# A change to a kernel

A Trainium2 kernel in raw Bass. Each change is traced through the code before it is run; then its result is given, and at the end why.

## The inputs

From the reference program:

~~~python
D_MODEL = 2048
BATCH = 1
SEQ = 256
DEPTH = 1
DEC_BATCH = 8
DEC_SEQ = 4
PAST_LEN = 1024
PAGE_SIZE = 128
A_HEADS = 8
A_DQK = 128
A_DV = 256
A_QK_W = A_HEADS * A_DQK
A_V_W = A_HEADS * A_DV
A_CHUNK = 64
GATE_CAP = 15.0
B_HEADS = 16
B_Q_LORA = 512
B_KV_LORA = 512
B_NOPE = 128
B_ROPE = 64
B_QK = B_NOPE + B_ROPE
B_V = 128
ROPE_THETA = 10000.0
Q_BLOCK = 128
ATTN_SCALE = B_QK ** -0.5
D_FF = 5632
CONV_W = 3
EPS = 1e-6
IN_SPLITS = (A_QK_W, A_QK_W, A_V_W, A_V_W, A_HEADS, A_HEADS, B_Q_LORA, B_KV_LORA, B_ROPE, D_MODEL, D_MODEL)
D_IN = sum(IN_SPLITS)
kernel_name = 'hybrid_mlstm_mla_convffn_step'
~~~

The reference program's inputs, by name, type and shape:

~~~text
x_prompt: float32 [1, 256, 2048]
x_sample: float32 [8, 4, 2048]
cache_kv_latent: float32 [1, 80, 128, 512]
cache_k_rope: float32 [1, 80, 128, 64]
state_mlstm_C: float32 [1, 8, 8, 128, 256]
state_mlstm_n: float32 [1, 8, 8, 128]
state_mlstm_m: float32 [1, 8, 8]
state_conv: float32 [1, 8, 2, 11264]
page_table: int32 [8, 8]
g_attn_norm: float32 [1, 2048]
w_in: float32 [1, 2048, 11344]
b_gates: float32 [1, 16]
g_q_a: float32 [1, 512]
w_uq: float32 [1, 512, 16, 192]
g_qk_nope_q: float32 [1, 128]
g_qk_rope_q: float32 [1, 32]
g_kv_a: float32 [1, 512]
w_uk: float32 [1, 512, 16, 128]
w_uv: float32 [1, 512, 16, 128]
g_qk_nope_k: float32 [1, 128]
g_qk_rope_k: float32 [1, 32]
g_mlstm_out: float32 [1, 2048]
w_branch_a: float32 [1, 2048, 2048]
w_branch_b: float32 [1, 2048, 2048]
w_out: float32 [1, 2048, 2048]
g_ffn_norm: float32 [1, 2048]
w_up: float32 [1, 2048, 11264]
w_conv: float32 [1, 3, 11264]
b_conv: float32 [1, 11264]
w_down: float32 [1, 5632, 2048]
~~~

## The kernel

This version passes the check below. Parts that the changes do not touch are left out, as marked.

~~~python
from contextlib import ExitStack
import numpy as np
import concourse.bass as bass
from concourse import mybir
F32 = mybir.dt.float32
F32R = mybir.dt.float32r
I32 = mybir.dt.int32
ALU = mybir.AluOpType
ACT = mybir.ActivationFunctionType
AX = mybir.AxisListType
P = 128
D = 2048
KC = D // P
S_P, NB, S_S = 256, 8, 4
# ... lines 15 to 18 left out
NPG = PAST // PAGE
NPOOL = 80
AH, DQK, DV = 8, 128, 256
BH, QL, KVL, NOPE, ROPE, BV = 16, 512, 512, 128, 64, 128
LC = KVL // P
# ... lines 24 to 42 left out
    def of(self, mul=1, add=0):
        if self.i is None:
            return self.c * mul + add
        return self.i * (self.step * mul) + (self.c * mul + add)
    def div(self, n, add=0, mul=1):
# ... lines 48 to 50 left out
    def mod(self, n):
        return self.c % n
def need(eng, sem, value):
    if isinstance(value, int) and value < 1:
        return
    eng.wait_ge(sem, value)
class Own:
    def __init__(self, sem):
        self.sem, self.count = sem, At(0)
    def step(self, eng, ins):
        ins.then_inc(self.sem, 1)
        self.count = self.count + 1
        eng.wait_ge(self.sem, self.count.of())
# ... lines 64 to 69 left out
def constants():
# ... lines 71 to 97 left out
    put("of_b", (r[:, None] // S_S == b[None, :]) * 1.0)
    put("first_of_b", (r[:, None] == S_S * b[None, :]) * 1.0)
    put("cols_of_b", np.broadcast_to((r[None, None, :] // S_S == b[None, :, None]) * 1.0, (P, NB, N_S)))
    put("pick", np.broadcast_to(np.eye(AH)[:, :, None], (AH, AH, P)))
    st = np.arange(S_S)
    put("new_seen", np.where((r[:, None, None] // S_S == b[None, :, None])
                             & (r[:, None, None] % S_S <= st[None, None, :]), 0, NEG))
# ... lines 105 to 108 left out
    pos[:N_S, 2] = PAST + np.arange(N_S) % S_S
# ... lines 110 to 114 left out
def build(nc, A, O):
    ctx = ExitStack()
    def sb(stack, name, shape, dt=F32):
        return stack.enter_context(nc.sbuf_tensor(name, shape, dt))
    def lasting(name):
        return ctx.enter_context(nc.semaphore(name))
    phase_sems = []
    def sem(name):
        phase_sems.append(nc.alloc_semaphore(name=name))
        return phase_sems[-1]
# ... lines 125 to 134 left out
    with ctx:
        bank = [ctx.enter_context(nc.psum_tensor(f"bank{i}", [P, 512], F32)) for i in range(8)]
# ... lines 137 to 150 left out
        def store(eng, dst, src, add=1):
            n_stored[0] += add
# ... lines 153 to 167 left out
        def w_load(sp, n, view, col, width=P, k0=0, kc=KC):
            need(sp, w_lo, n.of(1, -3))
            slot = stage[:, n.mod(4), :].rearrange("p (k m) -> p k m", m=P)
            src = view[:, k0:k0 + kc, bass.ds(col, width)]
            sp.dma_start(slot[:, 0:kc, 0:width], src).then_inc(w_landed[n.mod(4)], 16)
        def split_hi(act, n, width=P, kc=KC):
# ... lines 174 to 176 left out
            h = ws["hi"][:, n.mod(2), :].rearrange("p (k m) -> p k m", m=P)[:, 0:kc, 0:width]
            act.activation(h, a, ACT.Copy).then_inc(w_hi, 1)
        def split_lo(dve, n, width=P, kc=KC):
            need(dve, w_hi, n.of(1, 1))
            a = stage[:, n.mod(4), :].rearrange("p (k m) -> p k m", m=P)[:, 0:kc, 0:width]
            h = ws["hi"][:, n.mod(2), :].rearrange("p (k m) -> p k m", m=P)[:, 0:kc, 0:width]
            lo = ws["lo"][:, n.mod(2), :].rearrange("p (k m) -> p k m", m=P)[:, 0:kc, 0:width]
            dve.tensor_tensor(lo, a, h.bitcast(F32), ALU.subtract).then_inc(w_lo, 1)
        def block(pe, n, z, xH, xL, width=P, kc=KC, first=True, last=True):
# ... lines 186 to 189 left out
            for k in range(kc):
                hi = ws["hi"][:, n.mod(2), k * P:k * P + width]
                lo = ws["lo"][:, n.mod(2), k * P:k * P + width]
                pe.matmul(out, hi, xH(k), start=first and k == 0, stop=False)
                pe.matmul(out, hi, xL(k), start=False, stop=False)
                mm = pe.matmul(out, lo, xH(k), start=False, stop=last and k == kc - 1)
# ... lines 196 to 198 left out
        with ExitStack() as ph:
            rows = sb(ph, "gain_rows", [60, P])
            rows_zero, rows_in, rows_t = sem("rows_zero"), sem("rows_in"), sem("rows_t")
# ... lines 202 to 212 left out
                @blk.vector
                def _(dve):
                    dve.memset(rows[:], 0.0).then_inc(rows_zero, 1)
                    dve.wait_ge(rows_t, 1)
                    dve.tensor_copy(vec[:], bank[0][:, 0:60])
                @blk.tensor
                def _(pe):
                    pe.wait_ge(cst_in, 16)
                    pe.wait_ge(rows_in, 16 * 11)
                    pe.transpose(bank[0][:, 0:60], rows[:], ident[0:60, 0:60]).then_inc(rows_t, 1)
        kept = ctx.enter_context(ExitStack())
# ... lines 224 to 231 stand in the diff
        cnL = sb(kept, "cnL", [P, LC, P], F32R)
        lat_v = A["cache_kv_latent"][0]
        kr_v = A["cache_k_rope"][0]
        heads = kept.enter_context(ExitStack())
        ckvT = sb(heads, "ckvT", [P, LC, T])
        cqT = sb(heads, "cqT", [P, LC, T])
        zkr = sb(heads, "zkr", [ROPE + 2 * AH, T])
        page_in, uk_in = sem("page_in"), sem("uk_in")
        nm = {x: lasting("nm_" + x) for x in ("sq", "sum", "rt", "r", "y", "hi", "lo")}
        nm_calls = [0]
        def norm_parts(ph, tag):
            return dict(sq=sb(ph, "sq" + tag, [P, 2, T]), r=sb(ph, "r" + tag, [P, T]), y=sb(ph, "y" + tag, [P, 2, T]))
        class Norm:
            def __init__(self, buf, src, nch, gain, psum, H, L):
# ... lines 246 to 249 left out
                self.buf, self.src, self.n, self.gain, self.ps, self.H, self.L = buf, src, nch, gain, psum, H, L
            def add(self, pe, c):
                pe.wait_ge(nm["sq"], self.c0 + c + 1)
                pe.matmul(self.ps[:, 0:T], ones, self.buf["sq"][:, c % 2, :], start=c == 0,
                          stop=c == self.n - 1).then_inc(nm["sum"], 1)
            def tensor(self, pe):
                for c in range(self.n):
                    self.add(pe, c)
            def scalar(self, act, ready=lambda c: None):
# ... lines 259 to 265 left out
                act.activation(self.buf["r"][:], self.ps[:, 0:T], ACT.Sqrt, scale=1.0 / (self.n * P), bias=eps).then_inc(nm["rt"], 1)
                if self.H is not None:
                    for c in range(self.n):
                        act.wait_ge(nm["y"], self.c0 + c + 1)
                        act.activation(self.H[:, c, :], self.buf["y"][:, c % 2, :], ACT.Copy).then_inc(nm["hi"], 1)
            def vector(self, dve):
                dve.wait_ge(nm["rt"], self.k0 + 1)
                dve.reciprocal(self.buf["r"][:], self.buf["r"][:]).then_inc(nm["r"], 1)
                dve.wait_ge(nm["r"], self.k0 + 1)
                for c in range(self.n):
                    if self.H is not None:
                        if c >= 2:
                            dve.wait_ge(nm["lo"], self.lo0() + c - 1)
# ... lines 279 to 281 left out
                    dve.scalar_tensor_tensor(dst, self.src[:, c, :], vec[:, self.gain + c:self.gain + c + 1], self.buf["r"][:],
                                             ALU.mult, ALU.mult).then_inc(nm["y"], 1)
                    if self.H is not None and c >= 1:
                        self.low(dve, c - 1)
                if self.H is not None:
# ... lines 287 to 289 left out
            def low(self, dve, c):
                dve.wait_ge(nm["hi"], self.h0 + c + 1)
                dve.tensor_tensor(self.L[:, c, :], self.buf["y"][:, c % 2, :], self.H[:, c, :].bitcast(F32), ALU.subtract).then_inc(nm["lo"], 1)
        Norm.calls = 0
        splits = [0]
        def norm(buf, src, nch, gain, psum, H=None, L=None):
            x = Norm(buf, src, nch, gain, psum, H, L)
            x.h0 = splits[0]
            if H is not None:
# ... lines 299 to 308 left out
        gates_in = sem("gates_in")
        x_in, x_t, x_copied, x_ready = sem("x_in"), sem("x_t"), sem("x_copied"), sem("x_ready")
        W0 = ROPE + 2 * AH
        with ExitStack() as ph:
            xnH = sb(ph, "xnH_a", [P, KC, T], F32R)
            xnL = sb(ph, "xnL_a", [P, KC, T], F32R)
            ws["hi"] = sb(ph, "w_hi_a", [P, 2, KC * P], F32R)
            ws["lo"] = sb(ph, "w_lo_a", [P, 2, KC * P], F32R)
# ... lines 317 to 322 left out
            with nc.Block() as blk:
                @blk.sync
                def _(sp):
# ... lines 326 to 332 left out
                    sp.wait_ge(nm["lo"], KC)
# ... lines 334 to 337 left out
                def _(pe):
                    pe.wait_ge(x_in, 32)
                    for c in range(KC):
# ... lines 341 to 345 left out
                        if c >= 1:
                            nx.add(pe, c - 1)
                    nx.add(pe, KC - 1)
                    pe.wait_ge(nm["lo"], KC)
# ... lines 350 to 392 left out
        with ExitStack() as ph:
# ... lines 394 to 400 left out
            uq_in = [sem("uq_in0"), sem("uq_in1")]
            (q_mm, q_ev, q_m4, q_dif, q_rot, q_sq, q_ss, q_rt, q_rc, q_nrm, q_t, q_tev, q_zero) = (
                sem("q_" + x) for x in ("mm", "ev", "m4", "dif", "rot", "sq", "ss", "rt", "rc", "nrm", "t", "tev", "zero"))
            c_t, c_ev, c_rot = sem("c_t"), sem("c_ev"), sem("c_rot")
# ... lines 405 to 412 left out
            with nc.Block() as blk:
                @blk.sync
                def _(sp):
                    def load(g):
                        need(sp, q_mm, g.of(1, -1))
                        sp.dma_start(uq[:, g.mod(2)], uq_v[:, :, bass.ds(g.of() * GW, GW)]).then_inc(uq_in[g.mod(2)], 16)
# ... lines 419 to 517 left out
                def _(dve):
                    dve.memset(krg[:], 0.0).then_inc(q_zero, 1)
                    dve.memset(q_tok[:], 0.0).then_inc(q_zero, 1)
                    dve.scalar_tensor_tensor(gq[:, 0:1], vec[:, G_NQ:G_NQ + 1], SCALE, vec[:, G_NK:G_NK + 1], ALU.mult, ALU.mult).then_inc(q_zero, 1)
                    dve.scalar_tensor_tensor(gq[:, 1:2], vec[:, G_RQ:G_RQ + 1], SCALE, vec[:, G_RK:G_RK + 1], ALU.mult, ALU.mult).then_inc(q_zero, 1)
                    dve.wait_ge(c_ev, 2)
                    k1, k2 = krg[:, :, 0:h2], krg[:, :, h2:ROPE]
                    for j, (x, w) in enumerate(((k1, cos), (k2, sin), (k2, cos), (k1, sin))):
                        dve.tensor_tensor(rot[:, j, :, 0, :], x, w, ALU.mult).then_inc(c_rot, 1)
                    dve.wait_ge(c_rot, 4)
                    dve.tensor_tensor(krr[:, :, 0:h2], rot[:, 0, :, 0, :], rot[:, 1, :, 0, :], ALU.subtract).then_inc(q_dif, 1)
                    dve.tensor_tensor(krr[:, :, h2:], rot[:, 2, :, 0, :], rot[:, 3, :, 0, :], ALU.add).then_inc(q_dif, 1)
                    dve.wait_ge(q_dif, 2)
                    cb, sb_ = (x.unsqueeze(2).broadcast_to([P, 3, 2, h2]) for x in (cos, sin))
                    def rotate(g):
# ... lines 533 to 535 left out
                        for j, (x, w) in enumerate(((x1, cb), (x2, sb_), (x2, cb), (x1, sb_))):
                            dve.tensor_tensor(rot[:, j], x, w, ALU.mult).then_inc(q_m4, 1)
                        dve.wait_ge(q_m4, g.of(4, 4))
                        dve.tensor_tensor(x1, rot[:, 0], rot[:, 1], ALU.subtract).then_inc(q_rot, 1)
                        dve.tensor_tensor(x2, rot[:, 2], rot[:, 3], ALU.add).then_inc(q_rot, 1)
                    def scale(g):
                        dve.wait_ge(q_sq, g.of(1, 1))
                        dve.tensor_reduce(rq[:, g.mod(2), :].rearrange("p (t a) -> p t a", a=2), sqq[:], AX.X, ALU.add).then_inc(q_ss, 1)
# ... lines 544 to 547 left out
                        dve.tensor_tensor(q, q, rq[:, g.mod(2), :].unsqueeze(2).broadcast_to([P, 6, BQK]), ALU.mult).then_inc(q_nrm, 1)
# ... lines 549 to 555 left out
        with ExitStack() as ph:
# ... lines 557 to 563 left out
            (k_mm, k_ev, k_sq, k_ss, k_ad, k_rt, k_rc, k_sc, k_sr, k_t, k_tev, k_r2, k_s2) = (
                sem("k_" + x) for x in ("mm", "ev", "sq", "ss", "ad", "rt", "rc", "sc", "sr", "t", "tev", "r2", "s2"))
            u_t, u_ev, u_q, u_qev, u_qhi, u_cn = (sem("u_" + x) for x in ("t", "ev", "q", "qev", "qhi", "cn"))
            UNITS = [(t, g) for t in range(3) for g in range(4)]
            NTU = 8
            with nc.Block() as blk:
# ... lines 570 to 655 left out
                def _(dve):
# ... lines 657 to 665 left out
                    def absorbed(h):
                        dve.wait_ge(u_q, h + 1)
                        q_ = bank[6 + h % 2][:, 0:LC * N_S].rearrange("p (k b s) -> p k b s", k=LC, b=NB)
                        dve.tensor_copy(qlatH[:, :, :, h, :], q_).then_inc(u_qhi, 1)
                        dve.wait_ge(u_qhi, h + 1)
                        dve.tensor_tensor(qlatL[:, :, :, h, :], q_, qlatH[:, :, :, h, :].bitcast(F32), ALU.subtract).then_inc(u_qev, 1)
                    for u, (t, g) in enumerate(UNITS):
# ... lines 673 to 675 left out
                        dve.tensor_reduce(rkp[0:n, u % 2, :], sqk[0:n, u % 2, :].rearrange("p (a d) -> p a d", a=4), AX.X, ALU.add).then_inc(k_ss, 1)
                        dve.wait_ge(k_ss, u + 1)
                        dve.tensor_scalar(rkp[0:n, u % 2, :], rkp[0:n, u % 2, :], ssr2[0:n, t:t + 1], None, ALU.add).then_inc(k_ad, 1)
# ... lines 679 to 681 left out
                        else:
# ... lines 683 to 685 left out
                            dve.tensor_tensor(kk, kk, rkp[:, u % 2, :].unsqueeze(2).broadcast_to([P, 4, NOPE]), ALU.mult).then_inc(k_sc, 1)
                            need(dve, k_t, 2 * (u - 1))
                            dve.tensor_tensor(krh[:, u % 2], krr[:, t, :].unsqueeze(1).broadcast_to([P, 4, ROPE]),
                                              rkp[:, u % 2, :].unsqueeze(2).broadcast_to([P, 4, ROPE]), ALU.mult).then_inc(k_sr, 1)
# ... lines 690 to 692 left out
        with ExitStack() as ph:
# ... lines 694 to 701 left out
            uv_in = sem("uv_in")
            (e_q, e_v, e_vev, e_s, e_sm, e_mx, e_ex, e_rc, e_nm, e_t, e_tev, e_o, e_oev) = (
                sem("e_" + x) for x in ("q", "v", "vev", "s", "sm", "mx", "ex", "rc", "nm", "t", "tev", "o", "oev"))
            e_st = [sem("e_st0"), sem("e_st1")]
            PARTS = ((0, 128), (128, 384))
            seen = C("seen")
            with nc.Block() as blk:
                @blk.sync
                def _(sp):
                    for k in range(LC):
                        sp.dma_start(stage[:, k, :], A["w_uv"][0, k * P:(k + 1) * P].rearrange("c h d -> c (h d)")).then_inc(uv_in, 16)
                    def out(h):
                        sp.wait_ge(e_oev, h.of(1, 1))
                        sp.dma_start(hb_dram[:, bass.ds(h.of(), 1), 0:S_P].rearrange("p o t -> p (o t)"), ho[:, h.mod(2), :]).then_inc(e_st[h.mod(2)], 16)
# ... lines 716 to 721 left out
                def _(pe):
                    def scores(h):
# ... lines 724 to 732 left out
                        for t, (c0, c1) in enumerate(PARTS):
                            keys = slice(0, c1 - c0)
                            pe.matmul(bank[2 + a][:, c0:c1], qh[:, a, t * P:(t + 1) * P],
                                      KT[:, bass.ds(h.of(), 1), keys].rearrange("p o s -> p (o s)"), start=True, stop=False)
                            mm = pe.matmul(bank[2 + a][:, c0:c1], qrh[:, a, t * P:(t + 1) * P],
                                           krT[:, bass.ds(h.of(), 1), keys].rearrange("p o s -> p (o s)"), start=False, stop=True)
# ... lines 739 to 794 left out
                def _(dve):
                    def place(h):
                        a = h.mod(2)
                        need(dve, e_s, h.of(1, -1))
                        dve.tensor_copy(qh[:, a, :], qT[:, bass.ds(h.of(), 1), 0:S_P].rearrange("p o t -> p (o t)")).then_inc(e_q, 1)
                        dve.tensor_copy(qrh[:, a, :], qrT[:, bass.ds(h.of(), 1), 0:S_P].rearrange("p o t -> p (o t)")).then_inc(e_q, 1)
                    def soft(h):
# ... lines 802 to 804 left out
                        dve.tensor_tensor(sm[:, a, :], bank[2 + a][:, 0:3 * P], seen, ALU.add).then_inc(e_sm, 1)
                        dve.wait_ge(e_sm, h.of(1, 1))
                        for t, (c0, c1) in enumerate(PARTS):
                            dve.tensor_reduce(mx[:, a, t:t + 1], sm[:, a, c0:c1], AX.X, ALU.max, negate=True).then_inc(e_mx, 1)
                    def norm_(h):
# ... lines 810 to 813 left out
                        for t, (c0, c1) in enumerate(PARTS):
                            dve.tensor_scalar(sm[:, a, c0:c1], sm[:, a, c0:c1], sums[:, a, t:t + 1], None, ALU.mult).then_inc(e_nm, 1)
# ... lines 816 to 830 left out
        with ExitStack() as ph:
            NJ = NPG + 1
            HQ = BH * S_S
# ... lines 834 to 844 left out
            rk = sb(ph, "rk", [P, 2, NPG, BH])
            sc = sb(ph, "sc_s", [P, 2, NJ, HQ])
            scn = sb(ph, "scn", [N_S, NB, BH, S_S])
            mxp = sb(ph, "mxp", [P, 2, P])
            mxc = sb(ph, "mxc", [HQ, 2])
            mxw = sb(ph, "mxw", [HQ, 2, P])
            psums = sb(ph, "psums", [P, 2, HQ])
            rs = sb(ph, "rs", [HQ, 2])
            ol = sb(ph, "ol", [P, KVL])
            olat = sb(ph, "olat", [P, LC, BH, N_S])
            hs = sb(ph, "hs", [P, BH, N_S])
            krrT = sb(ph, "krrT", [ROPE, P])
            f_in = [[sem(f"f_in{b}_{j}") for j in range(2)] for b in range(2)]
# ... lines 858 to 866 stand in the diff
            def batches(body):
                body(At(0), False, False)
                body(At(1), True, False)
                def middle(i):
                    body(At(0, 2, i), True, False)
                    body(At(1, 2, i), True, False)
                def end():
                    body(At(NB - 2), True, False)
                    body(At(NB - 1), True, True)
                return middle, end
            with nc.Block() as blk:
                @blk.sync
                def _(sp):
                    def load(b, j):
                        v = sp.value_load(page[0:1, bass.ds(b.of(NPG, j), 1)], min_val=0, max_val=NPOOL - 1)
                        dst = latf[:, b.mod(2), j]
                        need(sp, f_o, b.of(NJ, j + 1 - 2 * NJ))
                        sp.dma_start(dst[:, 0:KVL], lat_v[bass.ds(v, 1)].rearrange("o p c -> (o p) c")).then_inc(f_in[b.mod(2)][j // HALF], 16)
                        sp.dma_start(dst[:, KVL:], kr_v[bass.ds(v, 1)].rearrange("o p c -> (o p) c")).then_inc(f_in[b.mod(2)][j // HALF], 16)
# ... lines 886 to 905 left out
                def _(pe):
                    def turn(b, j):
                        if j % HALF == 0:
                            pe.wait_ge(f_in[b.mod(2)][j // HALF], b.div(2, 1, 32 * HALF))
                        need(pe, f_lo, b.of(NPG, j))
                        need(pe, f_rt, b.of(NPG, j))
                        for k in range(LC):
                            pe.transpose(bank[4][:, k * P:(k + 1) * P], latf[:, b.mod(2), j, k * P:(k + 1) * P], ident)
                        pe.transpose(bank[7][0:ROPE, 0:P], latf[:, b.mod(2), j, KVL:], ident).then_inc(f_t, 1)
                    def keys(b, j):
                        a = j % 2
                        pe.wait_ge(f_lo, b.of(NPG, j + 1))
                        for g in range(4):
                            if b.i is None and b.c == 0 and j == 0:
                                pe.wait_ge(uk_lo, g + 1)
                            need(pe, n_sq, b.of(4 * NPG, 4 * j + g - 3))
                            cols = slice(g * GC, (g + 1) * GC)
                            for k in range(LC):
                                h, lo = latH[:, a, k * P:(k + 1) * P], latL[:, a, k * P:(k + 1) * P]
                                pe.matmul(bank[g][:], h, ukH[:, k, cols], start=k == 0, stop=False)
                                pe.matmul(bank[g][:], h, ukL[:, k, cols], start=False, stop=False)
                                mm = pe.matmul(bank[g][:], lo, ukH[:, k, cols], start=False, stop=k == LC - 1)
                            mm.then_inc(n_k, 1)
# ... lines 929 to 952 stand in the diff
                        pe.matmul(ps, krrT[:], qrS[:].rearrange("p h (b s) -> p b h s", b=NB), start=False, stop=True).then_inc(f_sn, 1)
                    def maxima(b):
                        pe.wait_ge(f_mxp, b.of(1, 1))
                        need(pe, f_oev, b.of(1))
                        pe.transpose(bank[6][:, 0:P], mxp[:, b.mod(2), :], ident).then_inc(f_mt, 1)
                    def spread(b):
                        pe.wait_ge(f_mw, b.of(1, 1))
                        pe.matmul(bank[6][:, P:P + HQ], mxw[:, b.mod(2), :], ident[0:HQ, 0:HQ], start=True, stop=True).then_inc(f_mb, 1)
                    def denominators(b):
                        pe.wait_ge(f_ps, b.of(1, 1))
                        pe.matmul(bank[6][0:HQ, 0:1], psums[:, b.mod(2), :], ones[:, 0:1], start=True, stop=True).then_inc(f_sum, 1)
                    def values(b, j0, j1):
# ... lines 965 to 967 left out
                        for j in range(j0, j1):
                            n = P if j < NPG else N_S
                            lat_ = latf[:, a, j, 0:KVL] if j < NPG else c_new[:]
                            pe.matmul(bank[6][0:HQ, :], sc[0:n, a, j, :], lat_, start=j == 0, stop=j == NJ - 1).then_inc(f_o, 1)
# ... lines 972 to 976 left out
                    def batch(b, post, last):
                        for j in range(NPG):
# ... lines 979 to 992 left out
                            if post and j == 5:
                                values(b - 1, 5, NJ)
                            if post and j == 6:
                                turn_out(b - 1)
                    pe.transpose(bank[6][0:ROPE, 0:N_S], krr[0:N_S, 2, :], ident[0:N_S, 0:N_S]).then_inc(f_kt, 1)
                    turn(At(0), 0)
                    pe.wait_ge(f_neg, 1)
# ... lines 1000 to 1007 left out
                    values(At(NB - 1), 0, NJ)
# ... lines 1009 to 1017 left out
                def _(act):
                    def hi(b, j):
                        act.wait_ge(f_t, b.of(NPG, j + 1))
                        need(act, f_s, b.of(NPG, j - 1))
                        act.activation(sqr[:, j % 2, :], latf[:, b.mod(2), j, KVL:], ACT.Square, accum_out=ssr[:, b.mod(2), j:j + 1])
                        act.activation(latH[:, j % 2, :], bank[4][:], ACT.Copy).then_inc(f_hi, 1)
                        act.activation(rT[:, j % 2, :], bank[7][0:ROPE, 0:P], ACT.Copy).then_inc(f_rt, 1)
# ... lines 1025 to 1029 left out
                    def root(b):
                        act.wait_ge(f_ra, b.of(1, 1))
                        act.activation(rk[:, b.mod(2)], rk[:, b.mod(2)], ACT.Sqrt, scale=1.0 / BQK, bias=eps).then_inc(f_rr, 1)
                    def exps(b):
                        a = b.mod(2)
                        act.wait_ge(f_sub, b.of(2, 2))
                        act.activation(sc[:, a, 0:NPG, :], sc[:, a, 0:NPG, :], ACT.Exp).then_inc(f_ex, 1)
                        act.activation(sc[0:N_S, a, NPG, :], sc[0:N_S, a, NPG, :], ACT.Exp).then_inc(f_ex, 1)
                    def batch(b, post, last):
                        for j in range(NPG):
                            if j + 1 < NPG:
                                hi(b, j + 1)
                            elif not last:
                                hi(b + 1, 0)
# ... lines 1044 to 1047 left out
                    act.wait_ge(f_kt, 1)
                    act.wait_ge(f_zero, 3)
                    act.activation(krrT[:, 0:N_S], bank[6][0:ROPE, 0:N_S], ACT.Copy).then_inc(f_neg, 1)
                    hi(At(0), 0)
# ... lines 1052 to 1061 left out
                        act.activation(hs[:, h, :], bank[h % 2][:, 0:N_S], ACT.Copy).then_inc(f_hev, 1)
                @blk.vector
                def _(dve):
                    dve.memset(krrT[:], 0.0).then_inc(f_zero, 1)
                    dve.memset(mxp[:], 0.0).then_inc(f_zero, 1)
                    dve.memset(ol[:], 0.0).then_inc(f_zero, 1)
                    dve.wait_ge(f_zero, 3)
                    def lo(b, j):
                        dve.wait_ge(f_hi, b.of(NPG, j + 1))
                        dve.tensor_tensor(latL[:, j % 2, :], bank[4][:], latH[:, j % 2, :].bitcast(F32), ALU.subtract).then_inc(f_lo, 1)
                    def sums(b, j):
                        for g in range(4):
# ... lines 1074 to 1091 stand in the diff
                        dve.wait_ge(f_m8, b.of(1, 1))
                        dve.wait_ge(f_snc, b.of(1, 1))
                        dve.tensor_tensor(mxp[0:N_S, a, 0:HQ], mxp[0:N_S, a, 0:HQ], sc[0:N_S, a, NPG, :], ALU.max).then_inc(f_mxp, 1)
                    def maxima(b):
                        a = b.mod(2)
                        dve.wait_ge(f_mt, b.of(1, 1))
                        dve.tensor_reduce(mxc[:, a:a + 1], bank[6][0:HQ, 0:P], AX.X, ALU.max).then_inc(f_mc, 1)
                        dve.wait_ge(f_mc, b.of(1, 1))
                        dve.tensor_copy(mxw[:, a, :], mxc[:, a:a + 1].broadcast_to([HQ, P])).then_inc(f_mw, 1)
                    def less(b):
                        a = b.mod(2)
                        dve.wait_ge(f_mb, b.of(1, 1))
                        mb = bank[6][:, P:P + HQ]
                        dve.tensor_tensor(sc[:, a, 0:NPG, :], sc[:, a, 0:NPG, :], mb.unsqueeze(1).broadcast_to([P, NPG, HQ]), ALU.subtract).then_inc(f_sub, 1)
                        dve.tensor_tensor(sc[0:N_S, a, NPG, :], sc[0:N_S, a, NPG, :], mb[0:N_S], ALU.subtract).then_inc(f_sub, 1)
                    def total(b):
                        a = b.mod(2)
                        dve.wait_ge(f_ex, b.of(2, 2))
                        dve.tensor_reduce(psums[:, a, :], sc[:, a, 0:NPG, :].rearrange("p j q -> p q j"), AX.X, ALU.add).then_inc(f_p8, 1)
                        dve.wait_ge(f_p8, b.of(1, 1))
                        dve.tensor_tensor(psums[0:N_S, a, :], psums[0:N_S, a, :], sc[0:N_S, a, NPG, :], ALU.add).then_inc(f_ps, 1)
                    def inverse(b):
                        dve.wait_ge(f_sum, b.of(1, 1))
                        dve.reciprocal(rs[:, b.mod(2):b.mod(2) + 1], bank[6][0:HQ, 0:1]).then_inc(f_rs, 1)
                    def out(b):
                        a = b.mod(2)
                        dve.wait_ge(f_o, b.of(NJ, NJ))
                        dve.wait_ge(f_rs, b.of(1, 1))
                        need(dve, f_ot, b.of(1))
                        dve.tensor_scalar(ol[0:HQ, :], bank[6][0:HQ, :], rs[:, a:a + 1], None, ALU.mult).then_inc(f_ol, 1)
                    def out_turned(b):
                        dve.wait_ge(f_ot, b.of(1, 1))
                        for k in range(LC):
                            ins = dve.tensor_copy(olat[:, k, :, bass.ds(b.of(S_S), S_S)],
                                                  bank[6][:, k * P:k * P + HQ].rearrange("p (h s) -> p h s", s=S_S))
                        ins.then_inc(f_oev, 1)
                    def batch(b, post, last):
                        for j in range(NPG):
                            if j + 1 < NPG:
# ... lines 1131 to 1136 stand in the diff
                            if post and j == 1:
                                less(b - 1)
                            if post and j == 2:
                                total(b - 1)
                            if post and j == 3:
                                inverse(b - 1)
                            if post and j == 5:
                                out(b - 1)
                            if post and j == 6:
                                out_turned(b - 1)
                        scale(b)
                    lo(At(0), 0)
# ... lines 1149 to 1152 left out
                    dve.wait_ge(f_sn, 1)
                    dve.tensor_tensor(scn[:], bank[5][0:N_S, :].rearrange("p (b h s) -> p b h s", b=NB, h=BH),
                                      rk_new[0:N_S].unsqueeze(1).unsqueeze(3).broadcast_to([N_S, NB, BH, S_S]), ALU.mult).then_inc(f_sn1, 1)
                    dve.wait_ge(f_sn1, 1)
                    dve.tensor_tensor(scn[:], scn[:], new_seen.unsqueeze(2).broadcast_to([N_S, NB, BH, S_S]), ALU.add).then_inc(f_scn, 1)
# ... lines 1158 to 1167 left out
        kept.close()
# ... lines 1169 to 1180 left out
        ws["hi"] = sb(ctx, "w_hi_b", [P, 2, KC * P], F32R)
        ws["lo"] = sb(ctx, "w_lo_b", [P, 2, KC * P], F32R)
# ... lines 1183 to 1191 left out
        with ExitStack() as ph:
# ... lines 1193 to 1206 left out
            g_in, g_pe, g_act, g_cp, g_a, g_row, g_red = (sem("g_" + x) for x in ("in", "pe", "act", "cp", "a", "row", "red"))
            vo = dve_own
            with nc.Block() as blk:
                @blk.sync
                def _(sp):
                    sp.dma_start(gb[:], A["b_gates"].broadcast_to([P, 2 * AH])).then_inc(g_in, 16)
                    for s in range(S_S):
                        sp.dma_start(m0s[s:N_S:S_S, :], A["state_mlstm_m"][0]).then_inc(g_in, 16)
# ... lines 1215 to 1221 left out
                    store(sp, O["mlstm_m_s"][0], m_out[0:N_S:S_S, 1, :])
# ... lines 1223 to 1267 left out
                def _(dve):
# ... lines 1269 to 1275 left out
                    dve.tensor_tensor(g3[:], gate_tok[:], gb[:].unsqueeze(1).broadcast_to([P, 3, 2 * AH]), ALU.add).then_inc(g_cp, 1)
# ... lines 1277 to 1281 left out
                    dve.tensor_tensor(ga[:], li[:], nb_[:, 0:3, :], ALU.add).then_inc(g_a, 1)
# ... lines 1283 to 1286 left out
                    for h in range(AH):
# ... lines 1288 to 1293 left out
                        dve.tensor_reduce(Me[:, 0, h:h + 1], row[:, 0:S_P], AX.X, ALU.max).then_inc(g_red, 1)
# ... lines 1295 to 1314 left out
                    dve.tensor_tensor(decm[:], dif[0:N_S, 7, :].unsqueeze(1).broadcast_to([N_S, NB, AH]),
                                      C("first_of_b").unsqueeze(2).broadcast_to([N_S, NB, AH]), ALU.mult).then_inc(g_a, 1)
                    dve.wait_ge(g_pe, 5)
                    dve.tensor_copy(decb[:].rearrange("p b h -> p (b h)"), bank[1][:, 0:NB * AH])
        with ExitStack() as ph:
# ... lines 1320 to 1341 left out
            H = {x: sem("h_" + x) for x in names}
            c_in = [sem("c_in0"), sem("c_in1")]
            c_out = [sem("c_out0"), sem("c_out1")]
            cp_out = [sem("cp_out0"), sem("cp_out1")]
# ... lines 1346 to 1359 left out
            with nc.Block() as blk:
                @blk.sync
                def _(sp):
                    def heads_(h, n, blocks, chain):
# ... lines 1364 to 1367 left out
                        sp.dma_start(Cs[:, a, :, 0:DV], A["state_mlstm_C"][0][:, bass.ds(h.of(), 1)].rearrange("b o d v -> d (b o) v")).then_inc(c_in[a], 16)
# ... lines 1369 to 1381 left out
                def _(pe):
                    def step(h, j):
# ... lines 1384 to 1406 left out
                        if j == 2:
                            pe.wait_ge(H["vc1"], h.of(2, 2))
                            pe.wait_ge(H["sc"], h.of(2, 2))
# ... lines 1410 to 1448 left out
                def _(act):
# ... lines 1450 to 1470 left out
                    def step(h, j):
                        a = h.mod(2)
                        if j == 0:
# ... lines 1474 to 1477 left out
                            act.activation(nmr[:], neg_MT[:], ACT.Copy, scale=ident[0:AH, bass.ds(h.of(), 1)]).then_inc(H["nmr"], 1)
# ... lines 1479 to 1484 left out
                        if j == 2:
                            act.wait_ge(H["num"], h.of(1, 1))
                            need(act, H["dn"], h.of(7))
                            act.activation(dws[:], bank[5][0:N_S, 0:DVE_], ACT.Copy, scale=gws[:, bass.ds(h.of(), 1)]).then_inc(H["ds"], 1)
# ... lines 1489 to 1494 left out
                            act.activation(ssm[:], ssm[:], ACT.Sqrt, scale=1.0 / DV, bias=eps).then_inc(H["rt"], 1)
                        if j == 3:
                            for c in range(2):
                                act.wait_ge(H["y"], h.of(2, c + 1))
                                act.activation(haH[:, bass.ds(h.of(2, c), 1), :].rearrange("p o t -> p (o t)"), yh[:, c, :], ACT.Copy).then_inc(H["H"], 1)
# ... lines 1500 to 1503 left out
                            act.dma_start(O["mlstm_C_p"][0, 0, bass.ds(h.of(), 1)].rearrange("o d v -> (o d) v"), Cp[:, a, 0:DV]).then_inc(cp_out[a], 16)
                            act.activation(n_all[:, bass.ds(h.of(), 1)], Cp[:, a, DV:], ACT.Copy).then_inc(H["nall"], 1)
                        if j == 5:
                            act.wait_ge(H["csu"], h.of(NB, NB))
                            act.dma_start(O["mlstm_C_s"][0][:, bass.ds(h.of(), 1)].rearrange("b o d v -> d (b o) v"), Cs[:, a, :, 0:DV]).then_inc(c_out[a], 16)
# ... lines 1509 to 1521 left out
                def _(pool):
                    def step(h, j):
                        if j == 0:
# ... lines 1525 to 1527 left out
                            pool.tensor_tensor(qm[:], qT_[:, a, S_P:].unsqueeze(1).broadcast_to([P, NB, N_S]),
                                               C("cols_of_b").rearrange("p (b s) -> p b s", b=NB), ALU.mult).then_inc(H["qm"], 1)
                            pool.wait_ge(H["kw"], h.of(3, 3))
                            need(pool, H["cs"], h.of(NB))
                            pool.tensor_tensor(km[:], kw[0:N_S, 2, :].unsqueeze(1).broadcast_to([N_S, NB, DQK]),
                                               C("of_b").unsqueeze(2).broadcast_to([N_S, NB, DQK]), ALU.mult).then_inc(H["km"], 1)
# ... lines 1534 to 1538 left out
                def _(dve):
                    def step(h, j):
                        a = h.mod(2)
                        col = bass.ds(h.of(), 1)
                        if j == 0:
# ... lines 1544 to 1546 left out
                            for t, (q0, n) in enumerate(TILES):
                                dve.tensor_scalar(kw[0:n, t, :], bank[4][0:n, t * P:(t + 1) * P], gwk[0:n, t, col], None, ALU.mult).then_inc(H["kw"], 1)
                            dve.wait_ge(c_in[a], h.div(2, 1, 16))
                            dve.tensor_copy(Cs[:, a, :, DV:].rearrange("p b o -> p (b o)"), nT[:, :, col].rearrange("p b o -> p (b o)")).then_inc(H["nc"], 1)
                        if j == 1:
                            dve.wait_ge(H["nm"], h.of(1, 1))
                            nm_ = bank[6]
                            dve.scalar_tensor_tensor(W[:, 0:S_P], nm_[:, 0:S_P], ga[:, 0, col], seen_t, ALU.add, ALU.min).then_inc(H["w"], 1)
                            dve.scalar_tensor_tensor(W[:, S_P:3 * P], nm_[:, P:S_P], ga[:, 1, col], seen_t[:, 0:P], ALU.add, ALU.min).then_inc(H["w"], 1)
                            dve.scalar_tensor_tensor(W[0:N_S, 3 * P:], nm_[0:N_S, S_P:T], ga[0:N_S, 2, col], seen_t_s, ALU.add, ALU.min).then_inc(H["w"], 1)
                            dve.wait_ge(H["ex"], h.of(2, 2))
                            dve.tensor_tensor(sc_[:, 0:3 * P], bank[5][:, 0:3 * P], W[:, 0:3 * P], ALU.mult).then_inc(H["sc"], 1)
                            dve.tensor_tensor(sc_[0:N_S, 3 * P:], bank[5][0:N_S, 3 * P:3 * P + N_S], W[0:N_S, 3 * P:], ALU.mult).then_inc(H["sc"], 1)
                        if j == 2:
                            dve.wait_ge(H["ds"], h.of(1, 1))
                            dve.tensor_tensor(ns[:], bank[7][0:N_S, 0:DVE_], dws[:], ALU.add).then_inc(H["dn"], 1)
# ... lines 1563 to 1702 left out
        def attention_parts(ph):
            def hi(act):
# ... lines 1705 to 1707 left out
            def lo(dve):
# ... lines 1709 to 2051 left out
~~~

## The check

Each version is built for the chip and then run in the instruction-level simulator with its race detector on. The run must end, and the outputs must be finite and agree with the reference within bounds. A version can fail by a data race, a semaphore race, a deadlock, NaN or inf, wrong values, a read of memory that it has not written, or a refusal by the build. The simulator fills memory that was never written with NaN and refuses most reads of bytes that still belong to an earlier tile. The race detector takes semaphore waits and drains, with what follows from them, as order. Queue order serves between TensorE's matmuls and transposes, except in the row-tile case below; on another engine it does not order a compute instruction's write after an earlier compute instruction's read, whatever the distance. It also counts as data races, when nothing orders them, two engines on one PSUM bank and 32-partition quadrant, reads included; two matmuls from different row tiles of one tiling mode into one bank and quadrant; and two Pool instructions in which different Q7 cores both read or both write the same 16 partitions, the cores being counted from each operand's start partition. A wait on an engine's compute instruction covers its earlier compute instructions. Most reads of SBUF or PSUM bytes last written under another tensor's name are refused, padding included.

## Change 1, to the kernel above

~~~diff
--- before.py
+++ after.py
@@ -224,8 +224,8 @@
         page = sb(kept, "page", [1, NB * NPG], I32)
         c_new = sb(kept, "c_new", [N_S, KVL])
         qrS = sb(kept, "qrS", [ROPE, BH, N_S])
-        qlatH = sb(kept, "qlatH", [P, LC, NB, BH, S_S], F32R)
-        qlatL = sb(kept, "qlatL", [P, LC, NB, BH, S_S], F32R)
+        qlat = sb(kept, "qlat", [P, LC, NB, 2, BH, S_S], F32R)
+        qlatH, qlatL = qlat[:, :, :, 0], qlat[:, :, :, 1]
         krr = sb(kept, "krr", [P, 3, ROPE])
         rk_new = sb(kept, "rk_new", [P, BH])
         cnH = sb(kept, "cnH", [P, LC, P], F32R)
@@ -858,9 +858,9 @@
             uk_land = [sem(f"uk_land{g}") for g in range(4)]
             uk_hi, uk_lo = sem("uk_hi"), sem("uk_lo")
             n_k, n_sq, n_red = (sem("n_" + x) for x in ("k", "sq", "red"))
-            (f_kt, f_neg, f_zero, f_sn, f_sn1, f_scn, f_t, f_hi, f_rt, f_lo, f_s, f_ra, f_rr, f_rc, f_sev, f_snc, f_m8, f_mxp,
+            (f_kt, f_fold, f_neg, f_zero, f_sn, f_sn1, f_scn, f_t, f_hi, f_rt, f_lo, f_s, f_ra, f_rr, f_rc, f_sev, f_snc, f_m8, f_mxp,
              f_mt, f_mc, f_mw, f_mb, f_sub, f_ex, f_p8, f_ps, f_sum, f_o, f_rs, f_ol, f_ot, f_oev, f_h, f_hev) = (
-                sem("f_" + x) for x in ("kt", "neg", "zero", "sn", "sn1", "scn", "t", "hi", "rt", "lo", "s", "ra", "rr", "rc", "sev", "snc",
+                sem("f_" + x) for x in ("kt", "fold", "neg", "zero", "sn", "sn1", "scn", "t", "hi", "rt", "lo", "s", "ra", "rr", "rc", "sev", "snc",
                                         "m8", "mxp", "mt", "mc", "mw", "mb", "sub", "ex", "p8", "ps", "sum", "o", "rs", "ol", "ot", "oev", "h", "hev"))
             new_seen = C("new_seen").rearrange("p (b s) -> p b s", b=NB)
             uk_v = A["w_uk"][0].rearrange("(k p) h d -> p k (h d)", p=P)
@@ -929,24 +929,21 @@
                     def scores(b, j):
                         a = j % 2
                         pe.wait_ge(f_rt, b.of(NPG, j + 1))
-                        if j == 0:
-                            if b.i is None and b.c == 0:
-                                pe.wait_ge(f_scn, 1)
-                            need(pe, f_sev, b.of(1))
-                        ps = bank[5][:, j * HQ:(j + 1) * HQ]
+                        if b.i is None and b.c == 0 and j == 0:
+                            pe.wait_ge(f_scn, 1)
+                        need(pe, f_fold, b.of(NPG, j))
+                        both = bank[5][:, 0:2 * HQ]
+                        ps = both[:, 0:HQ]
                         for k in range(LC):
                             h, lo = latH[:, a, k * P:(k + 1) * P], latL[:, a, k * P:(k + 1) * P]
-                            qh_ = qlatH[:, k, bass.ds(b.of(), 1)].rearrange("p o h s -> p (o h s)")
-                            ql_ = qlatL[:, k, bass.ds(b.of(), 1)].rearrange("p o h s -> p (o h s)")
-                            pe.matmul(ps, h, qh_, start=k == 0, stop=False)
-                            pe.matmul(ps, h, ql_, start=False, stop=False)
-                            pe.matmul(ps, lo, qh_, start=False, stop=False)
+                            pe.matmul(both, h, qlat[:, k, bass.ds(b.of(), 1)].rearrange("p o t h s -> p (o t h s)"), start=k == 0, stop=False)
+                            pe.matmul(ps, lo, qlat[:, k, bass.ds(b.of(), 1), 0].rearrange("p o h s -> p (o h s)"), start=False, stop=False)
                         pe.matmul(ps, rT[:, a, :], qrS[:, :, bass.ds(b.of(S_S), S_S)], start=False, stop=True).then_inc(f_s, 1)
                     def new_scores():
                         ps = bank[5][:]
                         for k in range(LC):
-                            qh_ = qlatH[:, k].rearrange("p b h s -> p (b h s)")
-                            ql_ = qlatL[:, k].rearrange("p b h s -> p (b h s)")
+                            qh_ = qlatH[:, k].rearrange("p b h s -> p b (h s)")
+                            ql_ = qlatL[:, k].rearrange("p b h s -> p b (h s)")
                             pe.matmul(ps, cnH[:, k, :], qh_, start=k == 0, stop=False)
                             pe.matmul(ps, cnH[:, k, :], ql_, start=False, stop=False)
                             pe.matmul(ps, cnL[:, k, :], qh_, start=False, stop=False)
@@ -1074,18 +1071,23 @@
                             dve.wait_ge(n_sq, b.of(4 * NPG, 4 * j + g + 1))
                             dve.tensor_reduce(rk[:, b.mod(2), j, g * 4:g * 4 + 4], sq[:, g % 2, :].rearrange("p (h d) -> p h d", d=NOPE), AX.X,
                                               ALU.add).then_inc(n_red, 1)
+                    def fold(b, j):
+                        if j == 0:
+                            need(dve, f_o, b.of(NJ, -NJ))
+                        dve.wait_ge(f_s, b.of(NPG, j + 1))
+                        both = bank[5][:, 0:2 * HQ].rearrange("p (t q) -> p q t", t=2)
+                        dve.tensor_reduce(sc[:, b.mod(2), j, :], both, AX.X, ALU.add).then_inc(f_fold, 1)
                     def scale(b):
                         a = b.mod(2)
+                        fold(b, NPG - 1)
                         dve.wait_ge(n_red, b.of(4 * NPG, 4 * NPG))
                         dve.tensor_tensor(rk[:, a], rk[:, a], ssr[:, a, :].unsqueeze(2).broadcast_to([P, NPG, BH]), ALU.add).then_inc(f_ra, 1)
                         dve.wait_ge(f_rr, b.of(1, 1))
                         dve.reciprocal(rk[:, a], rk[:, a]).then_inc(f_rc, 1)
                         dve.wait_ge(f_rc, b.of(1, 1))
-                        need(dve, f_o, b.of(NJ, -NJ))
-                        dve.wait_ge(f_s, b.of(NPG, NPG))
-                        dve.tensor_tensor(sc[:, a, 0:NPG, :].rearrange("p j (h s) -> p (j h) s", s=S_S),
-                                          bank[5][:].rearrange("p (x s) -> p x s", s=S_S),
-                                          rk[:, a].rearrange("p j h -> p (j h)").unsqueeze(2).broadcast_to([P, NPG * BH, S_S]), ALU.mult).then_inc(f_sev, 1)
+                        dve.wait_ge(f_fold, b.of(NPG, NPG))
+                        x_ = sc[:, a, 0:NPG, :].rearrange("p j (h s) -> p (j h) s", s=S_S)
+                        dve.tensor_tensor(x_, x_, rk[:, a].rearrange("p j h -> p (j h)").unsqueeze(2).broadcast_to([P, NPG * BH, S_S]), ALU.mult).then_inc(f_sev, 1)
                         dve.tensor_copy(sc[0:N_S, a, NPG, :], scn[:, bass.ds(b.of(), 1)].rearrange("p o h s -> p (o h s)")).then_inc(f_snc, 1)
                         dve.wait_ge(f_sev, b.of(1, 1))
                         dve.tensor_reduce(mxp[:, a, 0:HQ], sc[:, a, 0:NPG, :].rearrange("p j q -> p q j"), AX.X, ALU.max).then_inc(f_m8, 1)
@@ -1131,6 +1133,8 @@
                                 lo(b, j + 1)
                             elif not last:
                                 lo(b + 1, 0)
+                            if j >= 1:
+                                fold(b, j - 1)
                             sums(b, j)
                             if post and j == 0:
                                 maxima(b - 1)
~~~

### Trace

1. The hunks in order.
   - `qlatH` and `qlatL` become views `qlat[:, :, :, 0]` and `qlat[:, :, :, 1]` of one F32R tensor `[P, LC, NB, 2, BH, S_S]`.
   - Semaphore `f_fold` is added to the name tuple and to the string tuple.
   - PE `scores` uses columns 0:128 of bank 5 for every page j, waits on `f_fold`, and drops its `f_sev` wait. One matmul covers both query halves.
   - `new_scores` views become `p b (h s)`.
   - DVE gains `fold(b, j)`, from bank 5 into `sc[:, b%2, j, :]`. `scale` calls `fold(b, 7)` and then multiplies `sc` in place.
   - DVE `batch` calls `fold(b, j - 1)` between `lo` and `sums` for j ≥ 1.

2. Storage and views. Each old tensor held 4·8·16·4 = 2048 words per partition. The new one holds 4096 words, so the sum is unchanged.
   `absorbed(h)` writes `qlatH[:, :, :, h, :]`, now with k step 1024, b step 128 and s step 1, shape [P,4,8,4]. It writes `qlatL[...]` at offset 64 in each b. All 16 values of h together fill both halves under the name `qlat`. The RAW between hi and lo inside `absorbed` still has `dve.wait_ge(u_qhi, h + 1)`. The writes belong to an earlier Block than the reads in `scores`. Closed.

3. Is the `0` view groupable? `qlat[:, k, bass.ds(b.of(), 1), 0]` has shape [P,1,16,4] with the size-1 dim at step 128 while h·s covers 64. The kernel already groups a size-1 dim with a mismatched step: `KT[:, bass.ds(h.of(), 1), keys].rearrange("p o s -> p (o s)")` with `keys` only 128 long. The `both` operand has o=1, t step 64, h step 4 and s step 1, contiguous over 128.
   In `new_scores` (b, h, s) no longer merges, since b steps 128 over 64 elements. The new form keeps [P,8,64], 512 columns into `bank[5][:]`. That same `ps` already takes the 4-D moving operand `"p h (b s) -> p b h s"`, so a flat output with a multi-dim moving operand builds. Column order b, h, s is kept and matches the `scn` read. Closed.

4. PSUM bits and the sum in `scores`. k=0: `pe.matmul(both, h, ..., start=True)` clears the bits of bank 5 and overwrites columns 0:128. `lo` then adds into 0:64. k=1..3 add to both halves. The `rT` matmul adds to 0:64.
   Result: columns 0:64 hold h·qH + lo·qH + rope, and columns 64:128 hold h·qL. Their sum is the old score.
   Columns 64:128 never see `stop=True`. Is that a fault? The Trainium skill's PSUM page says that on hardware `last_mm` has no observable effect and a synchronised read of a partial sum is allowed. The start flag clears the bits of the whole bank, which would hurt an open group, but there is only one group and earlier pages have already left the bank, as step 5 shows.

5. Bank 5 between PE and DVE.
   - b=0, j=0: `need(pe, f_fold, 0)` is skipped. `pe.wait_ge(f_scn, 1)` covers the DVE read of bank 5 that made `scn`, which precedes it through `f_sn1`.
   - b=0, j=1: PE waits for f_fold ≥ 1, and `fold(0,0)` gives 1.
   - b=3, j=4: PE waits for 28, and the folds before (3,4) number 24+4 = 28.
   - b=7, j=7: PE waits for 63, with folds up to (7,6) giving 63.
   - j=0, b=1: the wait is 8, supplied by `fold(0,7)` in `scale(0)`.
   
   In the other direction `dve.wait_ge(f_s, b.of(NPG, j + 1))` waits on the last matmul of that page. PE and DVE never overlap on bank 5. Neither semaphore has a second kind of increment.

6. Fold shapes. `both` as `p q t` is [P,64,2]. A reduce over X gives [P,64], the shape of `sc[:, a, j, :]`. There is a single PSUM input, and the output is fp32 SBUF. Legal on VectorE.

7. WAR and WAW on `sc`. Slot a was last used by batch b-2. `fold(b,0)` does `need(dve, f_o, b.of(NJ, -NJ))`: for b=2 the value is 9, all of `values(0)`; for b=7 it is 54, `values` 0..5. For b=0 and b=1 the slot has had no earlier use.
   What about DVE's own reads of that slot? `total(b-2)` reads `sc` and waits `f_p8`. Its second read raises `f_ps`, on which PE `denominators` waits before `f_sum`, and `inverse` waits on that. ACT `exps` is covered by `f_ex` in `total`. `less` precedes the exps through `f_sub`. The `mxp` reads are followed by `f_m8` and by the `f_mxp`, `f_mt` chain. So every old access is ordered before `fold(b,0)`, and later folds follow it on DVE.
   The `sc[0:N_S, a, NPG, :]` copy in `scale` lost its own `f_o` wait, but the wait in `fold(b,0)` is earlier in the same stream. Closed.

8. In-place scaling. `dve.wait_ge(f_fold, b.of(NPG, NPG))` orders all 8 folds before `x_` is read. `f_rc` orders `rk`. The read-write goes element for element on identical patterns. `wait_ge(f_sev, b.of(1, 1))` precedes the max. Closed.

9. What did PE lose with `f_sev`? The wait said that `scale(b-1)` had read bank 5. Now the multiply in `scale` no longer reads the bank, and `fold(b-1,7)` is waited for. PE reads of `mxp` have `f_mxp`; `psums` has `f_ps`; `latH`/`latL` reuse has ACT's `need(act, f_s, ...)` followed by `f_hi`. Nothing printed leans on the removed wait.

10. Deadlock, middle trip b, j.
    - DVE: `lo(b,j+1)`, `fold(b,j-1)`, `sums(b,j)`, post work.
    - `lo(b,j+1)` needs ACT `hi(b,j+1)`, which needs `turn(b,j+1)` and f_s ≥ 8b+j, that is `scores(b,j-1)`.
    - `scores(b,j)` needs `fold(b,j-1)`, hence `lo(b,j+1)`, hence `turn(b,j+1)`.
    
    If PE issued `turn(b,j+1)` after `scores(b,j)`, this would be a cycle. The PE order is in lines 979 to 992, left out. The printed parts show a lookahead: the prologue `turn(At(0), 0)`, and ACT and DVE putting j+1 first in each trip. With turn first, `turn(b,j+1)` needs only f_lo and f_rt ≥ 8b+j+1, both from the trip before, so no cycle appears. The order itself cannot be verified from the printed lines.

11. Remaining cross edges.
    - `keys(b,j)` needs squares of page j-1, hence `sums(b,j-1)`, issued by DVE in trip j-1, before `fold(b,j-1)`.
    - `fold(b,j-1)` needs only PE work of trip j-1.
    - Post work: `less(b-1)` at j=1 comes after `fold(b,0)`, so PE can pass `scores(b,1)` before or after `spread`. `out(b-1)` at j=5 waits for `values`, printed at `post and j == 5`; `scores(b,5)` needs `fold(b,4)`, which DVE issues before `out`. `turn_out` at j=6 needs `f_ol` from trip 5, also before.
    - Last trip: `lo(b+1,0)` needs `hi(b+1,0)` with f_s ≥ 8b+7, that is `scores(b,6)`. Then `fold(b,6)`, `scores(b,7)`, `fold(b,7)` in `scale`. With `last` the `lo` is skipped and the chain still ends.

12. Counts and names. "kt","fold","neg" align with `f_kt, f_fold, f_neg`, so no later name shifts. One more semaphore joins a phase-local group; the total cannot be formed.

13. Weighing. No race, stale read, shape or numeric fault was found. The riskiest new access is the PE restart of bank 5 columns 0:128 on every page, closed by `need(pe, f_fold, b.of(NPG, j))`. The remaining doubt is the unseen PE trip order of step 10, which the lookahead prologue makes likely harmless. The forecast is a pass.

Verdict before the run: it passes the check (chance of passing: 85 in 100).

### Result

The version passed the check. It also gave the right result on a Trainium2 chip.

## Why change 1 passed

A near version failed with a data race:

~~~text
PsumBankConflict: PSUM bank conflict (core 0): DVE READ(bank5) and the earlier PE WRITE(bank5) both use PSUM bank 5, partitions 0-31, and nothing orders them: the earlier instruction is PE instruction #1366 and engine DVE is only synchronized with PE instructions through #1358.
Prior Instruction I-3681 :  PE Matmult out=[dt.float32@bank5_set+128:[[512, 128], [1, 64]]] in=[dt.float32r@qlat_set+3072:[[4096, 128], [1, 64]], dt.float32r@latL_set+896:[[1024, 128], [1, 128]]] start_tensor_calc=False stop_tensor_calc=False tile_size=(128, 128) tile_position=(0, 0) 
[cut]
~~~

From that version to this one:

~~~diff
--- before.py
+++ after.py
@@ -932,6 +932,6 @@
                         if b.i is None and b.c == 0 and j == 0:
                             pe.wait_ge(f_scn, 1)
-                        need(pe, f_fold, b.of(NPG, j - 3))
-                        both = bank[5][:, j % 4 * 2 * HQ:(j % 4 + 1) * 2 * HQ]
+                        need(pe, f_fold, b.of(NPG, j))
+                        both = bank[5][:, 0:2 * HQ]
                         ps = both[:, 0:HQ]
                         for k in range(LC):
@@ -1076,5 +1076,5 @@
                             need(dve, f_o, b.of(NJ, -NJ))
                         dve.wait_ge(f_s, b.of(NPG, j + 1))
-                        both = bank[5][:, j % 4 * 2 * HQ:(j % 4 + 1) * 2 * HQ].rearrange("p (t q) -> p q t", t=2)
+                        both = bank[5][:, 0:2 * HQ].rearrange("p (t q) -> p q t", t=2)
                         dve.tensor_reduce(sc[:, b.mod(2), j, :], both, AX.X, ALU.add).then_inc(f_fold, 1)
                     def scale(b):
@@ -1134,7 +1134,7 @@
                             elif not last:
                                 lo(b + 1, 0)
-                            sums(b, j)
                             if j >= 1:
                                 fold(b, j - 1)
+                            sums(b, j)
                             if post and j == 0:
                                 maxima(b - 1)
~~~

The easiest place to break is bank 5. Every page's scores now share it with a DVE read after each page. In `scores`, `need(pe, f_fold, b.of(NPG, j))` holds PE until all earlier folds have read the bank. In `fold`, `dve.wait_ge(f_s, b.of(NPG, j + 1))` holds DVE until the page's last matmul is done. So only one engine uses the bank at a time.

The near version gave each page one of four 128-column regions and waited for `b.of(NPG, j - 3)`. That protects only a region's reuse. The message shows a PE write at `bank5_set+128`, the start of region `j % 4 == 1`, with `qlat_set+3072` (k = 3, batch 0) and `latL_set+896` (odd page, k = 3). This is likely `scores` of page 1 beside `fold(0, 0)`; at page 1 the near wait value is -2, so no wait is emitted. The columns differ, but the bank and quadrant are the same.

The deciding rule is in the message and the Trainium skill's PSUM page: two engines must not use one bank and 32-partition quadrant at once, whatever the columns. The multi-region wait and slices broke it; the single region with the full `f_fold` count keeps it.

The trace in hindsight. The forecast was right. Step 5 decided it, with the wait counts 28 and 63 that keep PE and DVE apart on bank 5; both recount.

Step 11 is false in "`fold(b,j-1)` needs only PE work of trip j-1": `fold(b,0)` also does `need(dve, f_o, b.of(NJ, -NJ))`, 9 for b = 2. That needs `values(b-2)` complete, whose last pages are issued in batch b-1 at `post and j == 5`. It is still earlier, so the outcome stands. Step 10 is false in the same way where it says that `turn(b,j+1)` needs only `f_lo` and `f_rt`: at pages with `j % HALF == 0`, `turn` also waits for `f_in`, and from batch 2 on those loads wait for `f_o` of batch b-2. Those `values` too are issued by trip 5 of batch b-1, so no cycle follows.

Steps 10 and 11 rested on the left-out PE trip order, where the lookahead was guessed. The pass settles that doubt, and the semaphore total left open in step 12.

To carry over. When several results share a PSUM bank and another engine starts reading them one by one, check that each new write waits for every earlier read of that bank and quadrant, not merely for the reuse of its own columns.
